# A change to a kernel

A Trainium2 kernel in raw Bass. Each change is traced through the code before it is run; then its result is given, and at the end why.

## The inputs

From the reference program:

~~~python
D_MODEL = 1024
BATCH = 1
SEQ = 2048
DEPTH = 1
DEC_BATCH = 8
DEC_SEQ = 1
PAST_LEN = 512
PAGE_SIZE = 128
PLE_DIM = 256
LRU_WIDTH = 512
LRU_BLOCKS = 8
LRU_BLOCK = LRU_WIDTH // LRU_BLOCKS
CONV_WIDTH = 4
ATT_HEADS = 4
ATT_HD = 64
ATT_WIDTH = ATT_HEADS * 2 * ATT_HD
MIX_WIDTH = LRU_WIDTH + ATT_WIDTH
IN_WIDTH = 2 * LRU_WIDTH + 3 * ATT_WIDTH
SPLITS = (LRU_WIDTH, 2 * LRU_WIDTH, 2 * LRU_WIDTH + ATT_WIDTH, 2 * LRU_WIDTH + 2 * ATT_WIDTH)
ROT_DIM = ATT_HD // 4
ROPE_THETA = 500000.0
Q_BLOCK = 128
D_FF = -(-8 * D_MODEL // (3 * 256)) * 256
NEG_INF = -1e30
kernel_name = 'hymba_rglru_diffattn_decode_step'
~~~

The reference program's inputs, by name, type and shape:

~~~text
x_prompt: float32 [1, 2048, 1024]
x_sample: float32 [8, 1, 1024]
cache_k: float32 [1, 40, 128, 4, 128]
cache_v: float32 [1, 40, 128, 4, 128]
state_conv: float32 [1, 8, 3, 512]
state_h: float32 [1, 8, 512]
page_table: int32 [8, 4]
p_prompt: float32 [1, 1, 2048, 256]
p_sample: float32 [1, 8, 1, 256]
norm_pre_mix: float32 [1, 1024]
w_in: float32 [1, 1024, 2560]
conv_w: float32 [1, 4, 512]
conv_b: float32 [1, 512]
lru_w_a: float32 [1, 8, 64, 64]
lru_b_a: float32 [1, 8, 64]
lru_w_x: float32 [1, 8, 64, 64]
lru_b_x: float32 [1, 8, 64]
lru_L: float32 [1, 512]
lambda_q1: float32 [1, 64]
lambda_k1: float32 [1, 64]
lambda_q2: float32 [1, 64]
lambda_k2: float32 [1, 64]
subln_g: float32 [1, 128]
w_out: float32 [1, 1024, 1024]
norm_post_mix: float32 [1, 1024]
norm_pre_ffn: float32 [1, 1024]
ffn_w_gate: float32 [1, 1024, 2816]
ffn_w_up: float32 [1, 1024, 2816]
ffn_w_down: float32 [1, 2816, 1024]
norm_post_ffn: float32 [1, 1024]
ple_w_gate: float32 [1, 1024, 1024]
ple_w_proj: float32 [1, 256, 1024]
ple_norm: float32 [1, 1024]
~~~

## The kernel

This version passes the check below. Parts that the changes do not touch are left out, as marked.

~~~python
from contextlib import ExitStack
import numpy as np
import concourse.bass as bass
from concourse import mybir
F32 = mybir.dt.float32
F32R = mybir.dt.float32r
I32 = mybir.dt.int32
ALU = mybir.AluOpType
ACT = mybir.ActivationFunctionType
AX = mybir.AxisListType.X
P = 128
D = 1024
SEQ = 2048
GROUP = 512
GROUPS = SEQ // GROUP
TILES = GROUP // P
NS = 8
WIDE = GROUP + NS
KD = D // P
LRU = 512
LC = LRU // P
# ... lines 22 to 37 left out
class Chain:
    def __init__(self, eng, sem, base=0):
        self.eng, self.sem, self.base, self.n = eng, sem, base, 0
    def __call__(self, instruction):
        self.n += 1
        instruction.then_inc(self.sem, 1)
        self.eng.wait_ge(self.sem, self.base + self.n)
def wait_if_any(eng, sem, count):
    if not isinstance(count, int) or count > 0:
        eng.wait_ge(sem, count)
# ... lines 48 to 51 left out
def project(nc, io, split, pool_turn, shared, ahead):
    ctx = ExitStack()
    ident, ident_r, mask, nlam, sub_gain = shared
    kk, vv, qq, k_in, v_in, q_in, held, free = ahead
    at = [first for first, _ in free]
    def sb(name, shape, dt=F32):
        size = int(np.prod(shape[1:])) * (2 if dt == mybir.dt.bfloat16 else 4)
        size += -size % 32
        n = next(n for n, (_, end) in enumerate(free) if at[n] + size <= end)
        at[n] += size
        return nc.alloc_sbuf_tensor_at(name, shape, dt, offset=at[n] - size)
    sem = lambda name: nc.alloc_semaphore(name=name)
    CH = 10
    SLOTS = 4
    RAW = 2
    AHEAD = 2
    N_CONST = 2 + LC + 4 + 4
    JOBS = 20
# ... lines 70 to 75 stand in the diff
    ORDER = [(Q, 0), (Q, 1), (Q, 2), (Q, 3), (K, 0), (V, 0), (K, 1), (V, 1), (K, 2), (V, 2), (K, 3), (V, 3)]
    def staged(i, which, t):
        return 12 * i + ORDER.index((which, t))
    def turned(i, which, t):
        return 8 * i + 4 * which + t + 1
    def stores_of_slot(n):
        return sum(STORED[m] for m in range(n % ROWS, n + 1, ROWS))
    def wait_row_free(eng, n):
        if n < ROWS:
            return
        i, which, t = USES[n - ROWS]
        if which < V and t < TILES:
            eng.wait_ge(qk_turned, turned(i, which, t))
        if STORED[n - ROWS]:
            eng.wait_ge(rows_out[n % ROWS], 16 * stores_of_slot(n - ROWS))
    with ctx:
# ... lines 92 to 99 left out
        half_sp = sb("a_half_sp", [P, LC])
        neg_half_sp = sb("a_neg_half_sp", [P, LC])
        half_b = sb("a_half_gate_b", [P, 2, LC])
# ... lines 103 to 114 stand in the diff
        xc = sb("a_xc", [P, LC, GROUP])
        gg = sb("a_gg", [P, LC, GROUP])
        ri = sb("a_ri", [P, 2, GROUP])
        u = sb("a_u", [P, GROUP])
        aa = sb("a_aa", [P, 2, GROUP])
        rec = sb("a_rec", [P, GROUP])
        igx = sb("a_igx", [P, 2, GROUP])
# ... lines 122 to 124 left out
        rows = sb("a_rows", [P, ROWS, 512])
# ... lines 126 to 128 left out
        mask_in = rows[:, 3, 0:P]
        lam_in = rows[:, 3, P:3 * P].rearrange("p (n d) -> p n d", n=4)
        lam_t = rows[:, 3, 3 * P:].rearrange("p (n d) -> p n d", n=2)
        s_xl = sb("a_s_xl", [P, LC, NS])
        s_gg = sb("a_s_gg", [P, LC, NS])
        s_conv = sb("a_s_conv", [P, LC, TAPS - 1, NS])
# ... lines 135 to 140 stand in the diff
        SB_ = banks[6]
        def turn_bank(which, t):
            return TB[1] if which == K else TB[(t + 1) % 2]
# ... lines 144 to 157 left out
        dve_chain = sem("a_dve_chain")
# ... lines 159 to 162 left out
        lo_ready = sem("a_hT_ready")
        raw_in = [sem(f"a_raw_in{n}") for n in range(RAW)]
        w_hi = sem("a_w_hi")
        w_ready = sem("a_w_ready")
# ... lines 167 to 174 stand in the diff
        tanh_ready = sem("a_tanh_ready")
        quot_ready = sem("a_quotient_ready")
        root_ready = sem("a_root_ready")
        lru_done = sem("a_lru_done")
        rows_ready = sem("a_rows_ready")
        rows_out = [sem(f"a_rows_out{n}") for n in range(ROWS)]
# ... lines 181 to 216 left out
        def chunk_used(eng, n):
            i, c = divmod(n, CH)
            last = i == GROUPS - 1
            which = (c - 4) // 2
            if c in (4, 6):
                eng.wait_ge(half_used, 2 * i + which + 1)
# ... lines 223 to 233 stand in the diff
                sp.dma_start(x[:, 2 * pair:2 * pair + 2], x_v[i, 2 * pair:2 * pair + 2].rearrange("t p d -> p t d")).then_inc(x_in[pair], 16)
            def load_w(n):
                c = n % CH
# ... lines 237 to 241 left out
            sp.dma_start(gain[:], io["norm_pre_mix"].broadcast_to([P, D])).then_inc(norm_in, 16)
            sp.dma_start(ident[:], io["ident"]).then_inc(norm_in, 16)
# ... lines 244 to 266 left out
            for i in range(GROUPS):
                last = i == GROUPS - 1
                if last:
# ... lines 270 to 272 left out
                    sp.dma_start(state_rows[:, 0:3 * LRU], io["state_conv"][0].rearrange("b j n -> b (j n)")).then_inc(small_in, 16)
                    sp.dma_start(state_rows[:, 3 * LRU:], io["state_h"][0]).then_inc(small_in, 16)
# ... lines 275 to 283 left out
            sp.dma_start(io["conv_sample"][0, :, 2], x[0:NS, 0, 0:LRU]).then_inc(small_out, 16)
            sp.wait_ge(states_out, 2)
            sp.dma_start(io["conv_prompt"][0, 0], x[0:3, 1, 0:LRU]).then_inc(small_out, 16)
            def load_k(h):
                for a in range(2):
                    sp.dma_start(kk[a * HD:a * HD + HD, h].bitcast(F32), split["kT"][h, a, :, :, 0:GROUP].rearrange("c d t -> d c t")).then_inc(k_in[h], 16)
# ... lines 290 to 300 left out
            sp.wait_ge(w_ready, CH * GROUPS)
# ... lines 302 to 314 left out
            sp.dma_start(io["h_sample"][0], x[0:NS, 0, LRU:2 * LRU]).then_inc(small_out, 16)
            sp.wait_ge(states_out, 4)
            sp.dma_start(io["h_prompt"][0, 0].rearrange("(c p) -> c p", p=P), x[0:LC, 1, LRU:LRU + P]).then_inc(small_out, 16)
        @block.gpsimd
        def _(pool):
            pool.memset(eps[:], EPS)
            pool.memset(gate_w[:], 0.0).then_inc(ready0, 1)
            for i in range(GROUPS):
                last = i == GROUPS - 1
                def store_row(which, t):
# ... lines 325 to 327 left out
                    if t < TILES:
                        pool.dma_start((None, k_v, v_v)[which][i, t], rows[:, n % ROWS]).then_inc(rows_out[n % ROWS], 16)
                    else:
                        pool.dma_start(s_rows[which], rows[0:NS, n % ROWS]).then_inc(rows_out[n % ROWS], 16)
# ... lines 332 to 339 left out
                def store_lru(g):
                    pool.wait_ge(lru_done, LC * i + g + 1)
                    pool.sem_inc(pool_turn, 1)
                    pool.dma_start(mix_v[g, :, bass.ts(i, GROUP)], lo_out[:]).then_inc(lru_out, 16)
# ... lines 344 to 361 left out
            for n in range(ROWS):
                pool.wait_ge(rows_out[n], 16 * sum(STORED[n::ROWS]))
# ... lines 364 to 367 left out
        def _(act):
            link = Chain(act, act_chain)
            def split_in(n):
# ... lines 371 to 373 left out
                nc.scalar.activation(w[:, n % SLOTS, 0], raw[:, n % RAW], ACT.Copy).then_inc(w_hi, 1)
# ... lines 375 to 400 left out
            def norm_stats(i, pair):
# ... lines 402 to 408 left out
                nc.scalar.activation(ssq[:, 2 * pair:2 * pair + 2], ssq[:, 2 * pair:2 * pair + 2], ACT.Sqrt, bias=eps[:], scale=1.0 / D).then_inc(std_ready, 1)
            def sample_stats():
                act.wait_ge(x_in[0], 16 * GROUPS)
                link(nc.scalar.activation(junk[0:NS], x[0:NS, 0], ACT.Square, accum_out=ssq[0:NS, TILES:]))
                nc.scalar.activation(ssq[0:NS, TILES:], ssq[0:NS, TILES:], ACT.Sqrt, bias=eps[0:NS], scale=1.0 / D).then_inc(std_ready, 1)
            def hi_halves(i, t):
                col, n = t * P, P if t < TILES else NS
                for half in range(2):
# ... lines 417 to 423 stand in the diff
                act.wait_ge(job_done, JOBS * i + j + 1)
                if c < 2:
                    wait_if_any(act, xc_ready, LC * i)
                    nc.scalar.activation(xpad[:, fc, 3:], job_bank(j)[:], ACT.Copy).then_inc(job_free, 1)
# ... lines 428 to 451 stand in the diff
                if which < V:
                    act.wait_ge(qk_turned, turned(i, which, t))
                    src = turn_bank(which, t)
                else:
                    src = ACC[t]
                nc.scalar.activation(stage[:, m % STAGES, :, 0], src[:].rearrange("p (h e) -> p h e", h=HEADS), ACT.Copy).then_inc(stage_hi, 1)
# ... lines 458 to 478 left out
            for i in range(GROUPS):
                last = i == GROUPS - 1
                for c in range(8):
# ... lines 482 to 490 left out
                    if c == 1 and last:
                        act.wait_ge(states_turned, 1)
                        v = TB[0][:, 0:4 * LC * NS].rearrange("p (j c b) -> p c j b", j=4, b=NS)
                        nc.scalar.activation(s_conv[:], v[:, :, 0:3], ACT.Copy)
                        nc.scalar.activation(s_h[:], v[:, :, 3], ACT.Copy).then_inc(states_ready, 1)
# ... lines 496 to 509 stand in the diff
                        nc.scalar.activation(x[0:3, 1, 0:LRU], TB[1][0:3], ACT.Copy).then_inc(states_out, 1)
                    if c == 6:
                        for t in range(1, TILES):
                            stage_first(i, Q, t)
# ... lines 514 to 518 left out
                        gates(i, c - 2)
                for t in range(TILES):
                    stage_first(i, K, t)
# ... lines 522 to 533 stand in the diff
                        sample_chain(t)
                    if t and not last:
                        hi_halves(i + 1, t - 1)
                if not last:
                    hi_halves(i + 1, 3)
            act.wait_ge(states_turned, 3)
            nc.scalar.activation(x[0:NS, 0, LRU:2 * LRU], TB[0][0:NS], ACT.Copy).then_inc(states_out, 1)
            nc.scalar.activation(x[0:LC, 1, LRU:LRU + P], banks[7][0:LC, P:2 * P], ACT.Copy).then_inc(states_out, 1)
        @block.vector
        def _(dve):
# ... lines 544 to 547 left out
            def softplus():
# ... lines 549 to 553 left out
                V_.tensor_scalar(sp_t[:, 5], sp_t[:, 2], -1.0, 1e-30, ALU.add, ALU.max).then_inc(sp_chain_a, 1)
# ... lines 555 to 567 left out
            def split_lo(n):
                dve.wait_ge(w_hi, n + 1)
                V_.tensor_tensor(w[:, n % SLOTS, 1], raw[:, n % RAW], w[:, n % SLOTS, 0].bitcast(F32), ALU.subtract).then_inc(w_ready, 1)
            def lru_head(i, g):
# ... lines 572 to 576 left out
                V_.nop().then_inc(quot_ready, 1)
            def lru_tail(i, g):
# ... lines 579 to 584 left out
                V_.nop().then_inc(lru_done, 1)
# ... lines 586 to 594 left out
                    wait_if_any(dve, tp_done, 8 * i)
                V_.scalar_tensor_tensor(hn[0:n, t % 2], x[0:n, t % TILES], rstd[0:n, t:t + 1], gain[0:n], ALU.mult, ALU.mult).then_inc(hn_ready, 1)
            def lo_halves(i, t):
# ... lines 598 to 606 stand in the diff
                for j in range(1, TAPS):
                    link(V_.scalar_tensor_tensor(xc[:, fc], xpad[:, fc, j:j + GROUP], convw[:, fc, j:j + 1], xc[:, fc], ALU.mult, ALU.add))
# ... lines 609 to 621 stand in the diff
                cos = table[:, 0:1, :].broadcast_to([n, COMP, HALF])
                sin = table[:, 1:2, :].broadcast_to([n, COMP, HALF])
                V_.tensor_tensor(rt[0:n, 0], t1, cos, ALU.mult)
# ... lines 625 to 629 left out
                V_.nop().then_inc(rows_ready, 1)
            def stage_second(i, which, t):
                m = staged(i, which, t)
                dve.wait_ge(stage_hi, m + 1)
                src = turn_bank(which, t) if which < V else ACC[t]
                V_.tensor_tensor(stage[:, m % STAGES, :, 1], src[:].rearrange("p (h e) -> p h e", h=HEADS),
                                 stage[:, m % STAGES, :, 0].bitcast(F32), ALU.subtract).then_inc(stage_lo, 1)
                if which == V:
                    V_.nop().then_inc(rows_ready, 1)
            def over(v):
# ... lines 640 to 646 stand in the diff
                    tap = s_conv[:, :, j] if j < 3 else s_xl[:]
                    link(V_.tensor_tensor(s_w[:, 0], tap, over(convw[:, :, j]), ALU.mult))
                    link(V_.tensor_tensor(s_w[:, 7], s_w[:, 7], s_w[:, 0], ALU.add))
                V_.nop().then_inc(s_xc_ready, 1)
# ... lines 651 to 658 left out
            def sample_lru(t):
                if t == 0:
# ... lines 661 to 664 left out
                    V_.nop().then_inc(s_r_ready, 1)
                if t == 1:
                    dve.wait_ge(s_chain, 1)
                    link(V_.tensor_tensor(s_w[:, 0], s_ri[:, 0], over(sp8[:]), ALU.mult))
                    V_.nop().then_inc(s_t_ready, 1)
                    link(V_.tensor_tensor(s_w[:, 8], s_ri[:, 1], s_w[:, 7], ALU.mult))
                if t == 2:
                    dve.wait_ge(s_chain, 2)
                    link(V_.tensor_scalar(s_w[:, 3], s_w[:, 1], 1.0, None, ALU.add))
                    link(V_.reciprocal(s_w[:, 4], s_w[:, 3]))
                    link(V_.tensor_tensor(s_w[:, 5], s_w[:, 1], s_w[:, 4], ALU.mult))
                    V_.nop().then_inc(s_q_ready, 1)
                    link(V_.tensor_tensor(s_w[:, 9], s_w[:, 2], s_h[:], ALU.mult))
                if t == 3:
# ... lines 679 to 685 stand in the diff
            normed(0, 0)
            normed(0, 1)
            lo_halves(0, 0)
# ... lines 689 to 696 left out
            for i in range(GROUPS):
                last = i == GROUPS - 1
                for c in range(8):
                    if c == 6:
                        stage_second(i, Q, 0)
                    split_lo(CH * i + c + AHEAD)
                    if c == 0 and i == 0:
                        softplus()
# ... lines 705 to 716 stand in the diff
                        for t in range(TILES + (last and which == Q)):
                            rotate(i, which, t)
                    if c == 6:
                        for t in range(1, TILES):
                            stage_second(i, Q, t)
                    if c in (3, 4, 5, 7):
# ... lines 723 to 728 stand in the diff
                    stage_second(i, K, t)
                    if t == 0 and not last:
                        normed(i + 1, 1)
                        split_lo(CH * (i + 1))
                    if t == 0 and last:
                        rotate(i, K, TILES)
# ... lines 735 to 741 left out
                    if t and not last:
                        lo_halves(i + 1, t - 1)
                        if t < 3:
# ... lines 745 to 751 stand in the diff
            pe.wait_ge(norm_in, 32)
            def products(out, blocks, lhs, rhs, first=True, end=True):
                for k in range(blocks):
                    for n, (a, b) in enumerate(PRODUCTS):
                        ins = nc.tensor.matmul(out, lhs(k, a), rhs(k, b), start=first and k == 0 and n == 0,
                                               stop=end and k == blocks - 1 and n == 2)
                return ins
            def turn_x(i, t):
                n = P if t < TILES else NS
                pe.wait_ge(hn_ready, 4 * i + t + 1)
                for half in range(2):
                    wait_if_any(pe, lo_ready, max(8 * i + 2 * t + half - 1, 0))
                    if i and t < TILES and half:
                        pe.wait_ge(stage_lo, staged(i - 1, K, min(t + 1, 3)) + 1)
# ... lines 766 to 769 left out
            def turn_rows(i, which, t):
                n = USE[i, which, t]
                pe.wait_ge(rows_ready, n + 1)
                if which == K:
                    pe.wait_ge(stage_lo, staged(i, *((K, t - 1) if t else (Q, 3))) + 1)
                elif t >= 2:
# ... lines 776 to 781 stand in the diff
                    pe.wait_ge(states_out, 2)
                for h in range(HEADS):
                    ins = nc.tensor.transpose(turn_bank(which, t)[:, h * P:h * P + P], rows[:, n % ROWS, h * P:h * P + P], ident[:])
# ... lines 785 to 795 left out
            def feature_job(i, j, cols, half=None):
                s, f = (CH * i + j // 2) % SLOTS, j % 2
                wv = w[:, s].rearrange("p a (k n) -> p a k n", n=256)
                if j < 4:
                    if i:
                        pe.wait_ge(stage_lo, staged(i - 1, V, j) + 1)
                else:
                    pe.wait_ge(job_free, FREES * i + j - 3)
# ... lines 804 to 830 stand in the diff
            for t in range(2):
                turn_x(0, t)
            for i in range(GROUPS):
                last = i == GROUPS - 1
                near, far = slice(0, 2 * P), slice(2 * P, GROUP)
                pe.wait_ge(w_ready, CH * i + 1)
                pe.wait_ge(lo_ready, 8 * i + 4)
# ... lines 838 to 842 left out
                feature_job(i, 1, near, 1)
                pe.wait_ge(lo_ready, 8 * i + 8)
                for j in range(2):
# ... lines 846 to 853 stand in the diff
                        pe.wait_ge(small_in, 32)
                        for m in range(4 * LC):
                            ins = nc.tensor.transpose(TB[0][:, m * NS:m * NS + NS], state_rows[:, m * P:m * P + P], ident[0:NS, 0:NS])
# ... lines 857 to 864 stand in the diff
                    which, kh = (c - 4) // 2, c % 2
# ... lines 866 to 871 stand in the diff
                            gate(i, c - 2)
                        if c == 7 and t == 1 and last:
# ... lines 874 to 876 left out
                            pe.wait_ge(stage_lo, staged(i, Q, 3) + 1)
# ... lines 878 to 886 left out
                for c in (8, 9):
                    pe.wait_ge(w_ready, CH * i + c + 1)
# ... lines 889 to 906 left out
            nc.tensor.transpose(banks[7][0:LC, P:2 * P], hlast[:], ident[:]).then_inc(states_turned, 1)
def attend_first(nc, io, split, pool_turn, shared, early, cached, ahead):
# ... lines 909 to 912 left out
    at = [first for first, _ in free]
    def sb(name, shape, dt=F32):
        size = int(np.prod(shape[1:])) * (2 if dt == mybir.dt.bfloat16 else 4)
        size += -size % 32
        n = next(n for n, (_, end) in enumerate(free) if at[n] + size <= end)
        at[n] += size
        return nc.alloc_sbuf_tensor_at(name, shape, dt, offset=at[n] - size)
    sem = lambda name: nc.alloc_semaphore(name=name)
    ident, ident_r, mask, nlam, gain = shared
# ... lines 922 to 926 left out
    before = [sum(NK[:i]) for i in range(NT + 1)]
# ... lines 928 to 937 left out
    PRING, QRING, KRING, TRING = 6, 8, 4, 8
    END = NSTEP + TURN_O + 2
    FIRST = [("m", 0), ("m", 1), ("w", 0), ("w", 1)]
    with ctx:
# ... lines 942 to 958 left out
        S = [ctx.enter_context(nc.psum_tensor(f"e_S{n}", [P, 2, 512], F32)) for n in range(2)]
# ... lines 960 to 987 left out
        def _(sp):
            def load_q(i):
                g, h, t = i // 16, i // 4 % 4, i % 4
                cols = slice((4 * g + t) * P, (4 * g + t + 1) * P)
                if i >= QRING:
                    sp.wait_ge(s_done, last_of[i - QRING] + 1)
                for half in range(2):
                    sp.dma_start(qq[half * HD:half * HD + HD, i % QRING].rearrange("p a c t -> p (a c) t").bitcast(F32),
                                 split["qT"][h, :, :, :, cols].rearrange("a c d t -> d (a c) t")).then_inc(q_in[i % QRING], 16)
# ... lines 997 to 1020 left out
        def _(pool):
            for t in range(END):
                s = t - MULT
                if 0 <= s < NSTEP:
# ... lines 1025 to 1028 left out
                    part = p[:, s % PRING, 1, 0:n]
                    nc.gpsimd.tensor_scalar(part, part, coef[:, i % TRING, 1, kc:kc + 1], 1.0, ALU.mult, ALU.mult).then_inc(t2_ready, 1)
                for h in range(NH):
                    if t == last_of[4 * h + 3] + TURN_O + 1:
                        pool.wait_ge(out_ready, h + 1)
                        pool.sem_inc(pool_turn, 1)
                        pool.dma_start(out_v[h % HEADS, :, h // HEADS * GROUP:(h // HEADS + 1) * GROUP], oT[:, h % 2]).then_inc(stored[h % 2], 16)
        @block.scalar
        def _(act):
            A = nc.scalar
            for t in range(END):
                s = t - WHI
                if 0 <= s < NSTEP:
# ... lines 1042 to 1044 left out
                    A.activation(wT[:, s % 2, 0, 0:n], WT[:, 0:n], ACT.Copy).then_inc(wt_hi, 1)
                for h in range(NH):
                    if t == last_of[4 * h + 3] + TURN_O:
# ... lines 1048 to 1050 left out
                        A.activation(oT[:, h % 2], WT[:], ACT.Copy, scale=gain[:]).then_inc(out_ready, 1)
                s = t - OUT
                if 0 <= s < NSTEP and last_of[tile_of[s]] == s:
# ... lines 1054 to 1056 left out
                    A.activation(ob[:], O[:, 1], ACT.Copy).then_inc(ob_ready, 1)
# ... lines 1058 to 1206 left out
def feed(nc, io, split, sems, pool_turn, shared, early, cached, first_stored):
    ctx = ExitStack()
    sem = lambda name: sems.enter_context(nc.semaphore(name))
    ident, ident_r, mask, nlam, sub_gain = shared
    w, raw, mixA, raw_in, split_hi, split_ready = early
    pages, qb, table, table_in, pages_in, qb_in, free = cached
    CH, SLOTS, RAW, AHEAD = 84, 4, 3, 2
    PARTS = ((0, 8), (8, 16), (16, FB))
    LO = 32
# ... lines 1216 to 1219 left out
        for part, (b0, b1) in enumerate(PARTS):
# ... lines 1221 to 1252 left out
    ALL = [(i, item) for i in range(GROUPS) for item in group_items(i)]
    at = {key: n for n, key in enumerate(ALL)}
# ... lines 1255 to 1359 left out
    with ctx:
        top = [nc.sbuf_base + -nc.sbuf_base % 64]
        def sb(name, shape, dt=F32, offset=None):
            size = int(np.prod(shape[1:])) * (2 if dt == mybir.dt.bfloat16 else 4)
            if offset is None:
                offset, top[0] = top[0], top[0] + size + -size % 32
            return nc.alloc_sbuf_tensor_at(name, shape, dt, offset=offset)
# ... lines 1367 to 1373 left out
        rows = sb("c_rows", [P, TILES, D])
# ... lines 1375 to 1383 left out
        s_hT = sb("c_s_hT", [P, KD, LO + NS], F32R)
        s_pT = sb("c_s_pT", [P, 2, LO + NS], F32R)
        a_at = top[0]
        PRING, TRING = 5, 4
# ... lines 1388 to 1431 left out
        s_row = sb("c_s_row", [NS, D])
# ... lines 1433 to 1442 left out
        S = ctx.enter_context(nc.psum_tensor("b_S", [P, 2, 512], F32))
# ... lines 1444 to 1517 left out
        def source(c):
# ... lines 1519 to 1523 left out
            if c < 74:
                part, x = (0, c - 24) if c < 32 else ((1, c - 48) if c < 56 else (2, c - 68))
# ... lines 1526 to 1598 left out
        def _(sp):
# ... lines 1600 to 1646 left out
            def load_q(i):
                g, h, t = i // 16 + 1, i // 4 % 4, i % 4
                cols = slice((4 * g + t) * P, (4 * g + t + 1) * P)
# ... lines 1650 to 1737 left out
        def _(pool):
            for n, (i, item) in enumerate(ALL):
                s = valued(n)
                if s is not None:
# ... lines 1742 to 1746 left out
                    part = p[:, s % PRING, 1, 0:size(s)]
# ... lines 1748 to 1771 left out
        def _(act):
# ... lines 1773 to 1805 left out
            def hi_halves(i, name, t):
                for half in range(2):
                    wait_done(act, i, name, t, half)
                    bank = job[i, name, t, half][0]
                    A.activation(R1[:, 4 * half:4 * half + 4, 0, t * P:t * P + P], B[bank][:].rearrange("p (k t) -> p k t", k=4), ACT.Copy).then_inc(t_hi, 1)
# ... lines 1811 to 1993 left out
        def _(dve):
# ... lines 1995 to 2052 left out
            def add_rows(i, part, d, t):
                cols = slice(d * 512, d * 512 + 512)
# ... lines 2055 to 2068 left out
            def gated(i, d, t):
# ... lines 2070 to 2074 left out
                part = prow(t)[:, d * 512:d * 512 + 512]
# ... lines 2076 to 2295 left out
        def _(pe):
            T = nc.tensor
            def products(out, blocks, lhs, rhs, first=True, end=True):
                for k in range(blocks):
                    for n, (a, b) in enumerate(PRODUCTS):
                        ins = T.matmul(out, lhs(k, a), rhs(k, b), start=first and k == 0 and n == 0,
                                       stop=end and k == blocks - 1 and n == 2)
                return ins
            def sample_products(out, blocks, lhs, rhs, first=True, end=True):
                for k in range(blocks):
                    turn = [(LO + NS, 0), (NS, 1)]
                    for rows_, part in turn[::-1] if end and k == blocks - 1 else turn:
                        ins = T.matmul(out[0:rows_], lhs(k)[:, 0:rows_], rhs(k, part), start=first and k == 0 and part == 0,
                                       stop=end and k == blocks - 1 and part == 0)
                return ins
# ... lines 2311 to 2327 left out
            def turn_sample(src):
                for k in range(KD):
                    ins = T.transpose(ST[:, k * NS:k * NS + NS], src[:, k * P:k * P + P], ident[0:NS, 0:NS])
                ins.then_inc(st_done, 1)
            def turn_sample_f(b):
                pe.wait_ge(sf_ready, b + 1)
                part = b // 8
# ... lines 2335 to 2348 left out
            def sample_features(i, b):
                for which in range(2):
                    weights(i, gate_chunk(b) + which, 8)
                if b >= 2:
                    pe.wait_ge(sg_sum, b - 1)
                else:
                    pe.wait_ge(exp_done, 2 * NSTEP)
                pe.wait_ge(st_lo, S_SPLIT["hnT"])
                first = (CH * i + gate_chunk(b)) % SLOTS
                wv = w[:, first:first + 2].rearrange("p a r (k n) -> p a r k n", k=KD)
                sample_products(S[:, b % 2, 0:2 * P].rearrange("p (a n) -> p a n", a=2), KD, lambda k: s_hT[:, k],
                                lambda k, r: wv[:, :, r, k]).then_inc(sg_done, 1)
            def work(i, item):
                last, kind = i == LAST, item[0]
                if kind in ("mix0", "mix1"):
                    d, kp = (0, item[1]) if kind == "mix0" else (1, 0)
                    wv = weights(i, 4 * d + kp, 2)
# ... lines 2366 to 2379 left out
                if kind == "mix1t":
                    t = item[1]
                    if last and t == 0:
                        for kp in range(1, 4):
                            wv = weights(i, 4 + kp, 2)
                            sample_rows("mix", 0, 1, "mix", 2, lambda k: s_hT[:, 2 * kp + k], lambda k, r: wv[:, r, k], False, kp == 3)
                    for kp in range(1, 4):
                        wv = weights(i, 4 + kp, 2)
# ... lines 2388 to 2392 left out
                if kind in ("near", "far"):
                    pair = (0, 1) if kind == "near" else (2, 3)
                    cols = slice(pair[0] * P, pair[0] * P + 2 * P)
# ... lines 2396 to 2404 left out
                    for which in range(2):
                        wv = weights(i, 8 + which, 8)
# ... lines 2407 to 2419 left out
                if kind in ("gate", "up"):
# ... lines 2421 to 2436 left out
                    wv = weights(i, gate_chunk(b) + which, 8)
# ... lines 2438 to 2445 left out
                if kind == "down":
                    part, d, kp = item[1:]
                    b0, b1 = PARTS[part]
                    end = kp == (4, 4, 3)[part] - 1
                    if last and d == 0 and kp == 1:
                        turn_sample_f(b1 - 1)
                    wv = weights(i, down_chunk(part, d, kp), 2)
# ... lines 2453 to 2466 left out
                if kind == "downt":
                    t = item[1]
                    wait_bank(pe, i, "down", 2, 1, t)
                    for kp in range(3):
                        wv = weights(i, 71 + kp, 2)
# ... lines 2472 to 2477 left out
                if kind == "proj":
                    d = item[1]
                    wv = weights(i, 74 + d, 2)
# ... lines 2481 to 2498 left out
                if kind == "pg":
                    d, kp = item[1:]
                    wv = weights(i, 76 + 4 * d + kp, 2)
# ... lines 2502 to 2515 left out
                if kind == "pgt":
                    t = item[1]
                    if last and t == 0:
                        for kp in range(1, 4):
                            wv = weights(i, 80 + kp, 2)
                            sample_rows("pg", 0, 1, "x2T", 2, lambda k: s_hT[:, 2 * kp + k], lambda k, r: wv[:, r, k], False, kp == 3)
                    for kp in range(1, 4):
                        wv = weights(i, 80 + kp, 2)
# ... lines 2524 to 2528 left out
            for n, (i, item) in enumerate(ALL):
# ... lines 2530 to 2559 left out
                if s is not None:
# ... lines 2561 to 2570 left out
                    cols = size(s)
# ... lines 2572 to 2603 left out
def build(nc, io):
    with ExitStack() as sems:
# ... lines 2606 to 2608 left out
        with nc.sbuf_tensor("ident", [P, P], F32) as ident, nc.sbuf_tensor("ident_r", [P, P], F32R) as ident_r, \
                nc.sbuf_tensor("mask_r", [P, P], F32R) as mask, nc.sbuf_tensor("nlam", [P, 1], F32) as nlam, \
                nc.sbuf_tensor("sub_gain", [P, 1], F32) as sub_gain:
# ... lines 2612 to 2672 left out
    for name, shape in _OUTS:
        io[name] = nc.dram_tensor(f"out_{name}", shape, F32, kind="ExternalOutput").ap()
    for name, shape in _SCRATCH:
# ... lines 2676 to 2679 left out
~~~

## The check

Each version is built for the chip and then run in the instruction-level simulator with its race detector on. The run must end, and the outputs must be finite and agree with the reference within bounds. A version can fail by a data race, a semaphore race, a deadlock, NaN or inf, wrong values, a read of memory that it has not written, or a refusal by the build. The simulator fills memory that was never written with NaN and refuses most reads of bytes that still belong to an earlier tile. The race detector takes semaphore waits and drains, with what follows from them, as order. Queue order serves between TensorE's matmuls and transposes, except in the row-tile case below; on another engine it does not order a compute instruction's write after an earlier compute instruction's read, whatever the distance. It also counts as data races, when nothing orders them, two engines on one PSUM bank and 32-partition quadrant, reads included; two matmuls from different row tiles of one tiling mode into one bank and quadrant; and two Pool instructions in which different Q7 cores both read or both write the same 16 partitions, the cores being counted from each operand's start partition. A wait on an engine's compute instruction covers its earlier compute instructions. Most reads of SBUF or PSUM bytes last written under another tensor's name are refused, padding included.

## Change 1, to the kernel above

~~~diff
--- before.py
+++ after.py
@@ -70,6 +70,8 @@
     FREES = 16
     Q, K, V = range(3)
     ROWS, STAGES = 4, 3
+    LO = 32
+    S_CHUNKS = 4
     USES = [(i, which, t) for i in range(GROUPS) for which in range(3) for t in range(TILES + (i == GROUPS - 1))]
     USE = {u: n for n, u in enumerate(USES)}
     STORED = [not (which == Q and t < TILES) for i, which, t in USES]
@@ -103,12 +105,13 @@
         eps = sb("a_eps", [P, 1])
         rope = sb("a_rope", [P, SEQ // P, 2, HALF])
         rope_s = sb("a_rope_s", [NS, 2, HALF])
+        x_at = at[0]
         x = sb("a_x", [P, TILES, D])
         junk = sb("a_junk", [P, D], mybir.dt.bfloat16)
         ssq = sb("a_ssq", [P, TILES + 1])
         rstd = sb("a_rstd", [P, TILES + 1])
         hn = sb("a_hn", [P, 2, D])
-        hT = sb("a_hT", [P, 2, KD, WIDE], F32R)
+        hT = sb("a_hT", [P, 2, KD, GROUP], F32R)
         raw = nc.alloc_sbuf_tensor_at("a_raw", [P, RAW, 2048], F32, offset=held)
         w = nc.alloc_sbuf_tensor_at("a_w", [P, SLOTS, 2, 2048], F32R, offset=held + 16384)
         xpad = sb("a_xpad", [P, LC, TAPS - 1 + GROUP])
@@ -135,6 +138,8 @@
         s_h = sb("a_s_h", [P, LC, NS])
         s_w = sb("a_s_w", [P, 12, LC, NS])
         s_ri = sb("a_s_ri", [P, 2, LC, NS])
+        s_hT = nc.alloc_sbuf_tensor_at("a_s_hT", [P, KD, LO + NS], F32R, offset=x_at + 4 * (D + 640))
+        s_row = x[0:NS, 0]
         banks = [ctx.enter_context(nc.psum_tensor(f"a_bank{n}", [P, 512], F32)) for n in range(8)]
         TB = banks[0:2]
         ACC = banks[2:6]
@@ -167,8 +172,11 @@
         half_used = sem("a_half_used")
         job_done = sem("a_job_done")
         job_free = sem("a_job_free")
-        sjob_done = sem("a_sample_job_done")
-        sjob_free = sem("a_sample_job_free")
+        sjob_done = sem("a_sample_rows_done")
+        sjob_free = sem("a_sample_rows_taken")
+        s_cleared = sem("a_sample_hT_zeroed")
+        s_turned = sem("a_sample_rows_transposed")
+        s_copied = sem("a_sample_features_copied")
         xc_ready = sem("a_xc_ready")
         gate_done = sem("a_gate_done")
         gate_free = sem("a_gate_free")
@@ -223,11 +231,11 @@
             elif c < 4:
                 eng.wait_ge(job_done, JOBS * i + 2 * c + 2)
                 if last:
-                    eng.wait_ge(sjob_done, 2 * c + 2)
+                    eng.wait_ge(sjob_done, c + 1)
             else:
                 eng.wait_ge(job_done, JOBS * i + 8 + 4 * which + 4)
                 if last:
-                    eng.wait_ge(sjob_done, 8 + which + 1)
+                    eng.wait_ge(sjob_done, S_CHUNKS + which + 1)
         @block.sync
         def _(sp):
             def load_x(i, pair):
@@ -417,7 +425,9 @@
                     if i and t < TILES:
                         act.wait_ge(job_done, JOBS * (i - 1) + 16 + t + 1)
                     act.wait_ge(tp_done, 8 * i + 2 * t + half + 1)
-                    nc.scalar.activation(hT[:, 0, 4 * half:4 * half + 4, col:col + n],
+                    if t == TILES:
+                        act.wait_ge(s_cleared, 1)
+                    nc.scalar.activation(hT[:, 0, 4 * half:4 * half + 4, col:col + n] if t < TILES else s_hT[:, 4 * half:4 * half + 4, 0:NS],
                                          TB[half][:, 0:4 * n].rearrange("p (k t) -> p k t", k=4), ACT.Copy).then_inc(hi_ready, 1)
             def evacuate(i, c, f):
                 j, fc = 2 * c + f, (2 * c + f) % 4
@@ -428,24 +438,18 @@
                 else:
                     wait_if_any(act, lru_done, LC * i)
                     nc.scalar.activation(gg[:, fc], job_bank(j)[:], ACT.Gelu_apprx_tanh).then_inc(job_free, 1)
-            def evacuate_sample(c, f):
-                j, fc = 2 * c + f, (2 * c + f) % 4
-                act.wait_ge(sjob_done, j + 1)
-                if c < 2:
-                    nc.scalar.activation(s_xl[:, fc], SB_[:, 0:NS], ACT.Copy).then_inc(sjob_free, 1)
-                else:
-                    nc.scalar.activation(s_gg[:, fc], SB_[:, 0:NS], ACT.Gelu_apprx_tanh).then_inc(sjob_free, 1)
+            def copy_sample():
+                act.wait_ge(s_turned, 1)
+                v = TB[1][:, 0:2 * LC * NS].rearrange("p (a c b) -> p a c b", a=2, b=NS)
+                nc.scalar.activation(s_xl[:], v[:, 0], ACT.Copy).then_inc(s_copied, 1)
+                nc.scalar.activation(s_gg[:], v[:, 1], ACT.Gelu_apprx_tanh).then_inc(s_copied, 1)
             def raw_rows(i, which, t):
                 n = USE[i, which, t]
                 wait_row_free(act, n)
-                if t < TILES:
-                    act.wait_ge(job_done, JOBS * i + 8 + 4 * which + t + 1)
-                    ins = nc.scalar.activation(rows[:, n % ROWS], ACC[t][:], ACT.Copy)
-                    if which < V:
-                        ins.then_inc(job_free, 1)
-                else:
-                    act.wait_ge(sjob_done, 8 + which + 1)
-                    nc.scalar.activation(rows[0:NS, n % ROWS], SB_[0:NS], ACT.Copy).then_inc(sjob_free, 1)
+                act.wait_ge(job_done, JOBS * i + 8 + 4 * which + t + 1)
+                ins = nc.scalar.activation(rows[:, n % ROWS], ACC[t][:], ACT.Copy)
+                if which < V:
+                    ins.then_inc(job_free, 1)
             def stage_first(i, which, t):
                 m = staged(i, which, t)
                 wait_if_any(act, stage_out[m % STAGES], 16 * (m // STAGES))
@@ -496,14 +500,13 @@
                     if c < 4:
                         for f in range(2):
                             evacuate(i, c, f)
-                            if last:
-                                if c == 0 and f == 0:
-                                    hi_halves(i, TILES)
-                                evacuate_sample(c, f)
+                            if last and c == 0 and f == 0:
+                                hi_halves(i, TILES)
+                    if c == 5 and last:
+                        copy_sample()
                     if c in (5, 7):
-                        which = (c - 5) // 2
-                        for t in range(TILES + (last and which == Q)):
-                            raw_rows(i, which, t)
+                        for t in range(TILES):
+                            raw_rows(i, (c - 5) // 2, t)
                     if c == 7 and last:
                         act.wait_ge(states_turned, 2)
                         nc.scalar.activation(x[0:NS, 0, 0:LRU], TB[0][0:NS], ACT.Copy).then_inc(states_out, 1)
@@ -522,12 +525,8 @@
                     if t == 0 and not last:
                         norm_stats(i + 1, 1)
                         split_in(CH * (i + 1))
-                    if t == 0 and last:
-                        raw_rows(i, K, TILES)
                     if t == 3 and not last:
                         split_in(CH * (i + 1) + 1)
-                    if t == 3 and last:
-                        raw_rows(i, V, TILES)
                     raw_rows(i, V, t)
                     stage_first(i, V, t)
                     if last:
@@ -598,9 +597,10 @@
                 col, n = t * P, P if t < TILES else NS
                 for half in range(2):
                     dve.wait_ge(hi_ready, 8 * i + 2 * t + half + 1)
-                    dst = hT[:, :, 4 * half:4 * half + 4, col:col + n]
-                    V_.tensor_tensor(dst[:, 1], TB[half][:, 0:4 * n].rearrange("p (k t) -> p k t", k=4),
-                                     dst[:, 0].bitcast(F32), ALU.subtract).then_inc(lo_ready, 1)
+                    k = slice(4 * half, 4 * half + 4)
+                    high, low = (hT[:, 0, k, col:col + n], hT[:, 1, k, col:col + n]) if t < TILES else (s_hT[:, k, 0:NS], s_hT[:, k, LO:])
+                    V_.tensor_tensor(low, TB[half][:, 0:4 * n].rearrange("p (k t) -> p k t", k=4),
+                                     high.bitcast(F32), ALU.subtract).then_inc(lo_ready, 1)
             def convolve(i, fc):
                 dve.wait_ge(job_free, FREES * i + fc + 1)
                 link(V_.tensor_scalar(xc[:, fc], xpad[:, fc, 0:GROUP], convw[:, fc, 0:1], convb[:, fc:fc + 1], ALU.mult, ALU.add))
@@ -609,13 +609,24 @@
                 if i < GROUPS - 1:
                     link(V_.tensor_copy(xpad[:, fc, 0:3], xpad[:, fc, GROUP:GROUP + 3]))
                 V_.nop().then_inc(xc_ready, 1)
+            def take(n, dst, cols):
+                dve.wait_ge(sjob_done, n)
+                link(V_.tensor_copy(dst, SB_[LO:LO + NS, cols]))
+                link(V_.tensor_tensor(dst, dst, SB_[0:NS, cols], ALU.add))
+                V_.nop().then_inc(sjob_free, 1)
+            def take_features(c):
+                take(c + 1, s_row[:, c * 256:c * 256 + 256], slice(c % 2 * 256, c % 2 * 256 + 256))
+            def take_row(which):
+                n = USE[GROUPS - 1, which, TILES]
+                wait_row_free(dve, n)
+                take(S_CHUNKS + which + 1, rows[0:NS, n % ROWS], slice(0, LRU))
             def rotate(i, which, t):
                 m = USE[i, which, t]
                 n = P if t < TILES else NS
                 if t < TILES:
                     dve.wait_ge(job_free, FREES * i + 8 + 4 * which + t + 1)
                 else:
-                    dve.wait_ge(sjob_free, 8 + which + 1)
+                    take_row(which)
                 v = rows[0:n, m % ROWS].rearrange("p (c d) -> p c d", d=HD)
                 t1, t2 = v[:, :, 0:HALF], v[:, :, HALF:ROT]
                 table = rope[:, 4 * i + t] if t < TILES else rope_s[:]
@@ -640,7 +651,7 @@
                 return v.rearrange("p (c o) -> p c o", o=1).broadcast_to([P, LC, NS])
             def sample_conv():
                 dve.wait_ge(states_ready, 1)
-                dve.wait_ge(sjob_free, 4)
+                dve.wait_ge(s_copied, 1)
                 link(V_.tensor_tensor(s_w[:, 0], s_conv[:, :, 0], over(convw[:, :, 0]), ALU.mult))
                 link(V_.tensor_tensor(s_w[:, 7], s_w[:, 0], over(convb[:]), ALU.add))
                 for j in range(1, TAPS):
@@ -679,7 +690,7 @@
                     dve.wait_ge(s_chain, 3)
                     link(V_.tensor_tensor(s_w[:, 8], s_w[:, 8], s_w[:, 6], ALU.mult))
                     link(V_.tensor_tensor(s_w[:, 10], s_w[:, 8], s_w[:, 9], ALU.add))
-                    dve.wait_ge(sjob_free, 8)
+                    dve.wait_ge(s_copied, 2)
                     link(V_.tensor_tensor(s_w[:, 11], s_w[:, 10], s_gg[:], ALU.mult))
                     V_.nop().then_inc(small_ready, 1)
             dve.wait_ge(norm_in, 32)
@@ -705,12 +716,13 @@
                     if c == 1 and i == 0:
                         constants()
                     if c == 0 and last:
+                        V_.memset(s_hT[:].bitcast(F32), 0.0).then_inc(s_cleared, 1)
                         normed(i, TILES)
                         lo_halves(i, TILES)
                     if c < 2:
                         for f in range(2):
                             convolve(i, 2 * c + f)
-                    if c == 3 and last:
+                    if c == 5 and last:
                         sample_conv()
                     if c in (5, 7):
                         which = (c - 5) // 2
@@ -723,6 +735,8 @@
                         lru_tail(i, min(c - 3, 3))
                     if c in (2, 3, 4, 6):
                         lru_head(i, min(c - 2, 3))
+                    if c < S_CHUNKS and last:
+                        take_features(c)
                 if not last:
                     normed(i + 1, 0)
                 for t in range(TILES):
@@ -745,7 +759,7 @@
                             normed(i + 1, t + 1)
                 if not last:
                     lo_halves(i + 1, 3)
-            dve.wait_ge(sjob_free, 11)
+            take_row(V)
             V_.nop().then_inc(rows_ready, 1)
         @block.tensor
         def _(pe):
@@ -776,6 +790,8 @@
                     pe.wait_ge(stage_lo, staged(i, Q, t - 2) + 1)
                 elif t == 1 and i == GROUPS - 1:
                     pe.wait_ge(gate_free, 2 * LC * GROUPS)
+                elif t == 0 and i == GROUPS - 1:
+                    pe.wait_ge(s_copied, 2)
                 if which == K and t >= 2 and i < GROUPS - 1:
                     pe.wait_ge(lo_ready, 8 * (i + 1) + 2 * (t - 1))
                 if i == GROUPS - 1 and (which, t) == (K, 0):
@@ -804,27 +820,38 @@
                 k0, n = (0, KD) if half is None else (half * KD // 2, KD // 2)
                 return products(job_bank(j)[:, cols], n, lambda k, a: wv[:, a, k0 + k, f * P:f * P + P],
                                 lambda k, b: hT[:, b, k0 + k, cols], half != 1, half != 0)
-            def sample_job(i, j):
-                s, f = (CH * i + j // 2) % SLOTS, j % 2
-                wv = w[:, s].rearrange("p a (k n) -> p a k n", n=256)
-                if j:
-                    pe.wait_ge(sjob_free, j)
+            def sample_products(out, wv, k0, first, end):
+                n = wv.shape[2]
+                for k in range(n):
+                    turn = [(LO + NS, 0), (NS, 1)]
+                    for rows_, part in turn[::-1] if end and k == n - 1 else turn:
+                        ins = nc.tensor.matmul(out[0:rows_], s_hT[:, k0 + k, 0:rows_], wv[:, part, k], start=first and k == 0 and part == 0,
+                                               stop=end and k == n - 1 and part == 0)
+                return ins
+            def sample_features(i, c):
+                wv = w[:, (CH * i + c) % SLOTS].rearrange("p a (k n) -> p a k n", n=256)
+                if c:
+                    pe.wait_ge(sjob_free, c)
                 else:
                     pe.wait_ge(lo_ready, 8 * GROUPS + 2)
                     pe.wait_ge(gate_free, 2 * LC * i)
-                products(SB_[:, 0:NS], KD, lambda k, a: wv[:, a, k, f * P:f * P + P],
-                         lambda k, b: hT[:, b, k, GROUP:WIDE]).then_inc(sjob_done, 1)
+                sample_products(SB_[:, c % 2 * 256:c % 2 * 256 + 256], wv, 0, True, True).then_inc(sjob_done, 1)
+            def turn_sample():
+                pe.wait_ge(sjob_free, S_CHUNKS)
+                for m in range(2 * LC):
+                    ins = nc.tensor.transpose(TB[1][:, m * NS:m * NS + NS], s_row[:, m * P:m * P + P], ident[0:NS, 0:NS])
+                ins.then_inc(s_turned, 1)
             def token_half(i, which, kh, t):
                 wv = w[:, (CH * i + 4 + 2 * which + kh) % SLOTS].rearrange("p a (k n) -> p a k n", n=512)
-                col, n = t * P, P if t < TILES else NS
-                if kh == 0:
-                    if t < TILES:
+                if t < TILES:
+                    if kh == 0:
                         pe.wait_ge(job_free, FREES * i + 8 + 4 * which + t - 3)
-                    else:
-                        pe.wait_ge(sjob_free, 8 + which)
-                out = ACC[t][:] if t < TILES else SB_[0:n]
-                ins = products(out, 4, lambda k, a: hT[:, a, 4 * kh + k, col:col + n],
-                               lambda k, b: wv[:, b, k, :], kh == 0, kh == 1)
+                    ins = products(ACC[t][:], 4, lambda k, a: hT[:, a, 4 * kh + k, t * P:t * P + P],
+                                   lambda k, b: wv[:, b, k, :], kh == 0, kh == 1)
+                else:
+                    if kh == 0:
+                        pe.wait_ge(sjob_free, S_CHUNKS + which)
+                    ins = sample_products(SB_, wv, 4 * kh, kh == 0, kh == 1)
                 if kh == 1:
                     ins.then_inc(job_done if t < TILES else sjob_done, 1)
                 return ins
@@ -846,8 +873,7 @@
                     feature_job(i, j, far).then_inc(job_done, 1)
                 if last:
                     turn_x(i, TILES)
-                    for j in range(2):
-                        sample_job(i, j)
+                    sample_features(i, 0)
                 for c in range(1, 4):
                     pe.wait_ge(w_ready, CH * i + c + 1)
                     if c == 1 and last:
@@ -857,8 +883,8 @@
                         ins.then_inc(states_turned, 1)
                     for f in range(2):
                         feature_job(i, 2 * c + f, slice(0, GROUP)).then_inc(job_done, 1)
-                        if last:
-                            sample_job(i, 2 * c + f)
+                        if last and f:
+                            sample_features(i, c)
                         if f == 0 and c >= 2:
                             gate(i, c - 2)
                 for c in range(4, 8):
@@ -866,6 +892,8 @@
                     pe.wait_ge(w_ready, CH * i + c + 1)
                     for t in range(TILES):
                         ins = token_half(i, which, kh, t)
+                        if c == 5 and t == 0 and last:
+                            turn_sample()
                         if c == 6:
                             turn_rows(i, Q, t)
                         if c < 6 and t == 1:
~~~

### Trace

1. The diff, hunk by hunk.
- Constants `LO = 32`, `S_CHUNKS = 4`.
- `x_at = at[0]`; `hT` shrinks from `WIDE` to `GROUP` columns.
- New `s_hT`, [128, 8, 40] F32R, at `x_at + 4 * (D + 640)`; `s_row = x[0:NS, 0]`.
- New semaphores `s_cleared`, `s_turned`, `s_copied`.
- `chunk_used`: `sjob_done` counts become `c + 1` and `4 + which + 1`.
- ScalarE: `hi_halves` writes `s_hT` after `s_cleared`; `copy_sample` reads `TB[1]`; the sample evacuations and sample `raw_rows` are removed.
- VectorE: `lo_halves` writes `s_hT[:, k, LO:]`; new `take`, `take_features`, `take_row` read bank 6; new memset of `s_hT`; `sample_conv` moves to c = 5.
- TensorE: `sample_products`, `sample_features`, `turn_sample` (into `TB[1]`); `turn_rows` gains a wait on `s_copied`.

2. Where does `s_hT` lie? The offset is 4 × 1664 = 6656 bytes past `x_at`, and the size is 8 × 40 × 4 = 1280 bytes. If `x` is placed in the first free range, `x[:, 1]` spans bytes 4096 to 8192, and `s_hT` covers elements 640 to 960 of tile 1. The printed later users of tile 1 are `x[0:3, 1, 0:LRU]` (elements 0 to 512) and `x[0:LC, 1, LRU:LRU + P]` (512 to 640). Both end at or below 640. The contents of `free` are left out, so the range `x` takes cannot be confirmed.

3. Is the memset ordered after the last reads of `x[:, 1]` in group 3? The DMA `load_x(3, 0)` wrote those bytes, ScalarE read them in `norm_stats`, and VectorE read them in `normed(3, 1)`, the `scalar_tensor_tensor` that increments `hn_ready`. The memset has no wait of its own, and queue order on VectorE does not order a write after a read. Between them VectorE runs `lo_halves(3, 1)`, which waits `hi_ready >= 24 + 2 + 1 = 27`. That increment follows `act.wait_ge(tp_done, 27)`, and `turn_x(3, 1)` begins with `pe.wait_ge(hn_ready, 14)`, the count of `normed(3, 1)`. The chain orders the memset after that read; `normed` needs `rstd`, whose waits are left out. `lo_halves(3, 3)` likewise closes group 2's tail.

4. Who writes `s_hT` under its name before the first read? The memset covers all 1280 bytes. ScalarE waits `s_cleared >= 1` and writes columns 0 to 8. VectorE waits `hi_ready >= 33, 34` and writes columns 32 to 40, which orders it after the memset through ScalarE. TensorE waits `lo_ready >= 34` in `sample_features(3, 0)`. The memset goes through a `bitcast(F32)` view of an F32R matmul operand; the Trainium skill does not say whether the build accepts such a producer, so this stays open.

5. Bank 6, values and flags. For k = 0 the matmul with 40 output partitions has `start`; partitions 0 to 7 get hi × w_hi, 32 to 39 get lo × w_hi, and the 8-partition matmul adds hi × w_lo. By the Trainium skill, "PSUM — Partial Sum Buffer", the first matmul clears the bits of the bank on quadrants 0 and 1, so the 8-row matmul accumulates on bits just set. Chunks c = 0..3 use columns 0, 256, 0, 256 and each is a closed group that starts after `sjob_free >= c`. The token jobs use 512 columns, one bank. The sum of the two partition blocks gives three products.

6. Counts. `sjob_done` reaches 1 to 4 for the features, then 5, 6, 7 for Q, K, V; `chunk_used` and `take(n)` match. `sjob_free` is incremented once per `take`: 1 to 4, then 5 at `rotate(3, Q, 4)`, 6 at K, 7 at V. `token_half` waits 4, 5, 6. `turn_sample` waits 4, given at VectorE's c = 3. `copy_sample` at ScalarE's c = 5 waits `s_turned`, which TensorE gives after `token_half(3, Q, 1, 0)`; none of these depends on ScalarE's c = 5. `split_lo(37)` precedes `sample_conv` at c = 5, so `w_ready` is not held. No cycle appears.

7. `take`. The copy reads PSUM partitions 32 to 39 into SBUF partitions 0 to 7; both start at a quadrant boundary. The add has one PSUM input and one SBUF input, which is legal. Both are linked, so the `nop` follows completion. Overwriting `x[0:8, 0]` in `take_features(0)` comes after `lo_halves(3, 4)`, chained to `hn_ready >= 17`. `gate` is left out, so its bank and waits cannot be set against VectorE's reads of bank 6 at the end of c = 2 and c = 3; earlier ScalarE read bank 6 in program order with `gates`. The wait `gate_free >= 24` in `sample_features` suggests a shared bank, and the matter is open.

8. `copy_sample` against other users of `TB[1]`. `turn_sample` writes after `lo_ready >= 34`, the last earlier reader. The next writer, `turn_rows(3, Q, 0)` on `TB[(0 + 1) % 2]`, waits `s_copied >= 2`. The conv-state transposes at c = 7 come later on TensorE. This closes.

9. Removed block: `raw_rows` for t = 4, with its `wait_row_free(act, n)`. In group 3, `USE` runs Q 36 to 40, K 41 to 45, V 46 to 50. ScalarE used to write slot 0 for use 36, again for 40, then 44. Now VectorE writes 40. Does ScalarE's write of use 44 (K, t = 3, slot 0) stay ordered? `wait_row_free(act, 44)` waits `rows_out[0]` up to the store of use 40. The count cannot be reached early, since use 36 is not stored and that store is the last increment. Use 49 follows use 45 the same way through `rows_out[1]`. `take_row(Q)` waits `qk_turned >= 25`, from `turn_rows(3, Q, 0)` at TensorE's c = 6, which needs `rows_ready >= 37`, given by `rotate(3, Q, 0)` earlier, and `s_copied >= 2`. The order holds.

10. `take_row(K)`, use 45, waits `qk_turned >= 29` and the store of use 41. It stands after `stage_second(3, K, 0)`, which already needs 29. It waits `sjob_done >= 6`, and the place of `token_half(3, K, ·, 4)` is left out; the old `rotate` needed the same job. `take_row(V)` waits for the store of use 46; `rows_ready` still counts in use order.

11. Removed waits on `sjob_done` in ScalarE. At c = 7 ScalarE writes `x[0:NS, 0, 0:LRU]`, which is `s_row`. Its readers are the `turn_sample` transposes, covered by `act.wait_ge(s_turned, 1)`; its VectorE writers are covered through `sjob_free >= 4`. That write takes `TB[0]` after `states_turned >= 2`, from transposes that read `s_xl`, presumably; TensorE has passed `s_copied >= 2` by then. `sample_conv` waits `s_copied >= 1` and `sample_lru(3)` waits 2, both from one engine in order. The sample gate's wait on `s_xc_ready` is left out; if it stands before TensorE's c = 5 the move to c = 5 would form a cycle, and the printed `sample_chain` in the tail points later.

12. Weighing. No printed line gives a certain fault. The riskiest new accesses are the memset over `x[:, 1]`, closed by `dve.wait_ge(hi_ready, ...)` in `lo_halves`, and VectorE's reads of bank 6, closed against the sample jobs by `pe.wait_ge(sjob_free, c)`. The open points include the bank of `gate`, which rests on unseen lines, and the F32 memset of an F32R operand. The forecast is a pass, with a bank 6 race the likeliest alternative.

Verdict before the run: it passes the check (chance of passing: 57 in 100).

### Result

The version passed the check. It also gave the right result on a Trainium2 chip.

## Why change 1 passed

A near version failed with a data race:

~~~text
PsumBankConflict: PSUM bank conflict (core 0): DVE READ(a_bank6) and the earlier PE WRITE(a_bank6) both use PSUM bank 6, partitions 32-63, and nothing orders them: the earlier instruction is PE instruction #2032 and engine DVE is only synchronized with PE instructions through #2016.
Prior Instruction I-4990 :  PE Matmult out=[dt.float32@a_bank6_set+256:[[512, 40], [1, 256]]] in=[dt.float32r@a_w_73_set+14080:[[16384, 128], [1, 256]], dt.float32r@a_s_hT_95_set+280:[[320, 128], [1, 40]]] start_tensor_calc=False stop_tensor_calc=True tile_size=(128, 64) tile_position=(0, 0)  update:S[a_sample_rows_done]++1
[cut]
~~~

From that version to this one:

~~~diff
--- before.py
+++ after.py
@@ -723,6 +723,4 @@
                         for f in range(2):
                             convolve(i, 2 * c + f)
-                    if 1 <= c <= S_CHUNKS and last:
-                        take_features(c - 1)
                     if c == 5 and last:
                         sample_conv()
@@ -738,4 +736,6 @@
                     if c in (2, 3, 4, 6):
                         lru_head(i, min(c - 2, 3))
+                    if c < S_CHUNKS and last:
+                        take_features(c)
                 if not last:
                     normed(i + 1, 0)
@@ -832,5 +832,5 @@
                 wv = w[:, (CH * i + c) % SLOTS].rearrange("p a (k n) -> p a k n", n=256)
                 if c:
-                    wait_if_any(pe, sjob_free, c - 1)
+                    pe.wait_ge(sjob_free, c)
                 else:
                     pe.wait_ge(lo_ready, 8 * GROUPS + 2)
~~~

Bank 6 was the weak place. `sample_features` alternates between columns 0 to 256 and 256 to 512 of `SB_`, which looks like double buffering, but both halves lie in one bank. The Trainium skill, "PSUM — Partial Sum Buffer", states that two engines on one bank and quadrant collide even at disjoint columns. The message applies the same rule.

The line that holds is `pe.wait_ge(sjob_free, c)`: chunk c is written only after `take` has finished both linked reads of chunk c − 1.

The near version had `wait_if_any(pe, sjob_free, c - 1)`, which for c = 1 waits for nothing. I-4990 is the last matmul of that chunk. Its output starts at +256 on 40 partitions. Its weight offset is 14080 = 3 × 4096 + 7 × 256, slot 3, which is 31 % 4.

The message does not print the reader. It is likely the copy from `SB_[LO:LO + NS, cols]` in `take_features(0)`, which waits only for `sjob_done >= 1` and stood at VectorE's c = 1. The gap from #2016 to #2032 is 16, matching the chunk's 8 × 2 matmuls. The passing version also moves `take_features(c)` to the end of trip c; no run of the tightened wait alone is shown.

The trace in hindsight. Steps 5 and 12 decided it: step 5 noted that each chunk starts after `sjob_free >= c`, and step 12 named `pe.wait_ge(sjob_free, c)` as what orders VectorE's reads of bank 6 against the sample jobs. Step 5 did not state that disjoint columns of one bank still collide.

Several steps rested on left-out lines: 2 (`free`), 3 (the waits of `normed`), 7 (`gate`), 10 (where the K sample job is issued) and 11 (the wait on `s_xc_ready`, and "presumably" for `s_xl`).

The result settles the open doubts: the build accepted the F32 memset of `s_hT`, the detector reported no race with `gate`, and moving `sample_conv` formed no cycle.

To carry over. When successive matmul groups alternate between column halves of one PSUM tensor, check whether the halves share a bank and quadrant. If they do, and another engine's reads of a group wait only for that group, each group must wait for that engine's reads of the group just before it, not of the group two back.
